# A change to a kernel

A Trainium2 kernel in Tile. Each change is traced through the code before it is run; then its result is given, and at the end why.

## The inputs

From the reference program:

~~~python
D_MODEL = 1024
BATCH = 1
SEQ = 512
DEPTH = 2
N_MIXERS = 2
N_A_LAYERS = (DEPTH + 1) // 2
N_B_LAYERS = DEPTH // 2
DIL_CONFIGS = ((128, 1), (512, 4), (2048, 16))
N_GROUPS = len(DIL_CONFIGS)
A_HEADS = 8
A_HEAD_DIM = 128
A_WIDTH = A_HEADS * A_HEAD_DIM
A_QKV_COLS = 3 * N_GROUPS * A_WIDTH
B_HEADS = 8
Q_LORA = 256
KV_LORA = 128
NOPE_DIM = 128
ROPE_DIM = 64
V_DIM = 128
QK_DIM = NOPE_DIM + ROPE_DIM
B_IN_COLS = Q_LORA + KV_LORA + ROPE_DIM
D_FF = 4 * D_MODEL
ROPE_THETA = 10000.0
EPS = 1e-6
Q_BLOCK = 128
NEG_FILL = -1e30
kernel_name = "hybrid_dilated_mla_encoder"
_drawn_inputs = setup_inputs
def setup_inputs(seed: int = 0) -> dict:
    key = jax.random.key(seed)
    ks = jax.random.split(key, 16)
    def w(k, shape, fan_in):
        return jax.random.normal(k, shape, jnp.float32) * (fan_in ** -0.5)
    def gain(k, shape):
        return 1.0 + 0.05 * jax.random.normal(k, shape, jnp.float32)
    return {
        "x": jax.random.normal(ks[0], (BATCH, SEQ, D_MODEL), jnp.float32),
        "norm_mix": gain(ks[1], (DEPTH, D_MODEL)),
        "norm_ffn": gain(ks[2], (DEPTH, D_MODEL)),
        "a_w_qkv": w(ks[3], (N_A_LAYERS, D_MODEL, A_QKV_COLS), D_MODEL),
        "a_q_gain": gain(ks[4], (N_A_LAYERS, N_GROUPS, A_HEAD_DIM)),
        "a_k_gain": gain(ks[5], (N_A_LAYERS, N_GROUPS, A_HEAD_DIM)),
        "a_w_o": w(ks[6], (N_A_LAYERS, A_WIDTH, D_MODEL), A_WIDTH),
        "b_w_in": w(ks[7], (N_B_LAYERS, D_MODEL, B_IN_COLS), D_MODEL),
        "b_q_a_gain": gain(ks[8], (N_B_LAYERS, Q_LORA)),
        "b_w_qb": w(ks[9], (N_B_LAYERS, Q_LORA, B_HEADS * QK_DIM), Q_LORA),
        "b_kv_a_gain": gain(ks[10], (N_B_LAYERS, KV_LORA)),
        "b_w_kvb": w(ks[11], (N_B_LAYERS, KV_LORA, B_HEADS * (NOPE_DIM + V_DIM)), KV_LORA),
        "b_q_gain": gain(ks[12], (N_B_LAYERS, QK_DIM)),
        "b_k_gain": gain(ks[13], (N_B_LAYERS, QK_DIM)),
        "b_w_o": w(ks[14], (N_B_LAYERS, B_HEADS * V_DIM, D_MODEL), B_HEADS * V_DIM),
        "ffn_w1": w(jax.random.fold_in(ks[15], 0), (DEPTH, D_MODEL, D_FF), D_MODEL),
        "ffn_w2": w(jax.random.fold_in(ks[15], 1), (DEPTH, D_FF, D_MODEL), D_FF),
    }
def setup_inputs(seed=0):
    import zlib
    import numpy as np
    out = dict(_drawn_inputs(seed))
    spreads = {}
    factors = {'norm_mix': 3.711,
     'a_q_gain': 8.0,
     'a_k_gain': 8.0,
     'b_q_a_gain': 8.0,
     'b_kv_a_gain': 4.39,
     'b_q_gain': 8.0,
     'b_k_gain': 8.0}
    for name, (base, spread) in spreads.items():
        noise = np.random.default_rng([zlib.crc32(name.encode()), seed]).standard_normal(out[name].shape)
        drawn = base * np.exp(spread * noise) if base else spread * noise
        out[name] = __import__('jax').numpy.asarray(drawn.astype(out[name].dtype))
    for name, factor in factors.items():
        out[name] = (out[name] * factor).astype(out[name].dtype)
    return out
~~~

## The kernel

This version passes the check below. Parts that the changes do not touch are left out, as marked.

~~~python
import math
from contextlib import ExitStack
import numpy as np
import concourse.bass as bass
import concourse.tile as tile
from concourse import mybir
from concourse._compat import with_exitstack
F32 = mybir.dt.float32
F32R = mybir.dt.float32r
AF = mybir.ActivationFunctionType
ALU = mybir.AluOpType
AX = mybir.AxisListType
PSUM = bass.MemoryType.PSUM
P = 128
S = 512
NT = S // P
D = 1024
KD = D // P
NG = 3
HA = 8
HB = 8
DH = 128
QL, KVL, RD = 256, 128, 64
QKD = DH + RD
# ... lines 25 to 29 left out
SCALE_B = 1.0 / math.sqrt(QKD)
# ... lines 31 to 35 left out
C_COSA = C_SINB + NT * 32
C_SINA = C_COSA + NT * 64
# ... lines 38 to 45 left out
C_KEEP = C_COSA
# ... lines 47 to 70 left out
def encoder_kernel(ctx: ExitStack, tc: tile.TileContext, x, norm_mix, norm_ffn, a_w_qkv, a_q_gain, a_k_gain,
# ... lines 72 to 74 left out
    V, A, G, PE = nc.vector, nc.scalar, nc.gpsimd, nc.tensor
    uid = [0]
    def nm(s):
        uid[0] += 1
        return f"{s}_{uid[0]}"
    x_v = x[0].rearrange("(m r) d -> m r d", r=NT)
    out_v = out[0].rearrange("(m r) d -> m r d", r=NT)
    cpool = ctx.enter_context(tc.tile_pool(name="cpool", bufs=1))
    big = ctx.enter_context(tc.tile_pool(name="big", bufs=1))
    wp = ctx.enter_context(tc.tile_pool(name="wp", bufs=4))
    gp = ctx.enter_context(tc.tile_pool(name="gp", bufs=1))
    st = ctx.enter_context(tc.tile_pool(name="st", bufs=6))
    acc_p = ctx.enter_context(tc.tile_pool(name="acc_p", bufs=4, space=PSUM))
# ... lines 88 to 94 stand in the diff
    def transpose(o, i):
        PE.transpose(o, i, ident)
    def rstd_of(ss, n, dim, name):
        v = st.tile([P, 8], F32, tag="rs_v", name=nm("rs_v"))
        G.tensor_scalar(v[:, :n], ss, 1.0 / dim, EPS, op0=ALU.mult, op1=ALU.add)
# ... lines 100 to 118 stand in the diff
        kt0 = 0
        for gi, g in enumerate(groups):
# ... lines 121 to 143 stand in the diff
            return [(ah, hi[:, :n], sl), (ah, lo[:, :n], sl), (al, hi[:, :n], sl)]
        return mm
# ... lines 146 to 154 stand in the diff
        for half in range(2):
            tp = tp_p.tile([P, 512], F32, tag="tp", name=nm("tp"))
            for j in range(4):
                transpose(tp[:, j * P:(j + 1) * P], xn[:, (half * 4 + j) * P:(half * 4 + j + 1) * P])
            hi = hT[:, half * 4:half * 4 + 4, 0, r * P:(r + 1) * P]
            lo = hT[:, half * 4:half * 4 + 4, 1, r * P:(r + 1) * P]
            tv = tp.rearrange("p (k t) -> p k t", k=4)
            A.activation(hi, tv, AF.Copy)
            V.tensor_tensor(lo, tv, hi.bitcast(F32), op=ALU.subtract)
    def gain_table(src, n, name):
        t = gp.tile([P, D], F32, tag="gain", name=nm(name))
        nc.sync.dma_start(t[:, :n], src.partition_broadcast(P))
        return t
    def new_hT():
# ... lines 169 to 182 stand in the diff
            tc.tile_pool(name="adram", bufs=2, space=bass.MemoryType.DRAM) as ad:
        ca = ap_.tile([P, C_ALL - C_KEEP], F32, name="ca")
        nc.sync.dma_start(ca, consts[:, C_KEEP:C_ALL])
        def cc(a, b):
            return ca[:, a - C_KEEP:b - C_KEEP]
        cosA = cc(C_COSA, C_SINA).rearrange("p (r d) -> p r d", r=NT)
        sinA = cc(C_SINA, C_M1).rearrange("p (r d) -> p r d", r=NT)
        m1, m2 = cc(C_M1, C_M2), cc(C_M2, C_M0)
        m0 = cc(C_M0, C_SEL).rearrange("p (i k) -> p i k", i=NT)
        sel, r4, sel2, i4 = cc(C_SEL, C_R4), cc(C_R4, C_SEL2), cc(C_SEL2, C_I4), cc(C_I4, C_ALL)
# ... lines 193 to 210 stand in the diff
                a4 = acc.rearrange("p (c d) -> p c d", c=4)
                a5 = acc.rearrange("p (t h d) -> p t h d", t=2, h=2)
                ss = st.tile([P, 8], F32, tag="qss", name=nm("qss"))
                junk = aw.tile([P, P], F32, tag="junk", name=nm("junk"), bufs=1)
                for c in range(4):
                    A.activation(junk, a4[:, c], AF.Square, accum_out=ss[:, c:c + 1])
                t1 = aw.tile([P, 4, DH], F32, tag="t1", name=nm("t1"))
                t2 = aw.tile([P, 4, DH], F32, tag="t2", name=nm("t2"))
                t15 = t1.rearrange("p (t h) d -> p t h d", t=2)
                t25 = t2.rearrange("p (t h) d -> p t h d", t=2)
                V.tensor_tensor(t15, a5, cosg[g][:, r].unsqueeze(2).broadcast_to([P, 2, 2, DH]), op=ALU.mult)
                for hf in range(2):
                    o_ = 64 - hf * 64
                    V.tensor_tensor(t25[:, :, :, hf * 64:hf * 64 + 64], a5[:, :, :, o_:o_ + 64],
                                    sing[g][:, r, :, o_:o_ + 64].unsqueeze(2).broadcast_to([P, 2, 2, 64]),
                                    op=ALU.mult)
                rs = rstd_of(ss[:, 0:4], 4, DH, "qrs")
                G.tensor_tensor(t1, t1, t2, op=ALU.add)
                G.tensor_tensor(t1, t1, rs.unsqueeze(2).broadcast_to([P, 4, DH]), op=ALU.mult)
                tp = tp_p.tile([P, 512], F32, tag="tp", name=nm("tp"))
                for c in range(4):
                    transpose(tp[:, c * P:(c + 1) * P], t1[:, c])
                tv = tp.rearrange("p (c t) -> p c t", c=4)
                if g == 0:
                    dst = qkT.rearrange("p c (m r) -> p c m r", r=NT)[:, :, :, r]
# ... lines 236 to 243 stand in the diff
                for part in range(2 if g == 0 else 1):
                    sc = sc_p.tile([P, 512], F32, tag="sc", name=nm("sc"))
                    pt = Pt[g][h]
                    if g == 0:
                        for ii in range(2):
                            i = 2 * part + ii
                            q_i = qT[:, i * P:(i + 1) * P]
                            PE.matmul(sc[:, ii * 256:ii * 256 + 128], lhsT=q_i, rhs=kT[:, i * P:(i + 1) * P],
                                      start=True, stop=True)
                            base, step = SEG_A[i], SEG_B[i] - SEG_A[i]
                            for s_, off in ((0, SEG_A[i]), (1, SEG_B[i])):
                                PE.matmul(sc[:, ii * 256 + 128 + 64 * s_:ii * 256 + 192 + 64 * s_], lhsT=q_i,
# ... lines 256 to 276 left out
            vt = aw.tile([P, NT, NG, DH], F32, tag="vt", name=nm("vt"))
            def evac(r, acc):
                A.activation(vt[:, r], acc[:, :384].rearrange("p (g d) -> p g d", g=NG), AF.Copy)
# ... lines 280 to 289 left out
            ps = sc_p.tile([P, 512], F32, tag="sc", name=nm("scm"))
# ... lines 291 to 295 left out
            mx = st.tile([P, 2, NT], F32, tag="mx", name=nm("mx"), bufs=2)
# ... lines 297 to 315 left out
            ps2 = sc_p.tile([P, 512], F32, tag="sc", name=nm("scm"))
# ... lines 317 to 324 left out
        def pv(b, h, Pt, vt, v0n, v0c):
            pts = []
            for g in (1, 2):
                tp = tp_p.tile([P, 512], F32, tag="tp", name=nm("tp"))
                for r in range(NT):
                    transpose(tp[:, r * P:(r + 1) * P], Pt[g][h][:, r])
                pT = aw.tile([P, 512], F32, tag="pT", name=nm("pT"), bufs=4)
                V.tensor_copy(pT, tp)
                pts.append(pT)
            for part in range(2):
                tp = tp_p.tile([P, 512], F32, tag="tp", name=nm("tp"))
                for i in range(NT):
                    transpose(tp[:, i * P:(i + 1) * P], Pt[0][h][:, i, part * P:(part + 1) * P])
                pT = aw.tile([P, 512], F32, tag="pT", name=nm("pT"), bufs=4)
# ... lines 339 to 341 left out
            o = sc_p.tile([P, 512], F32, tag="sc", name=nm("sco"))
            ov = o.rearrange("p (r m) -> p r m", r=NT)
            for r in range(NT):
                for g in (1, 2):
                    PE.matmul(o[:, r * P:(r + 1) * P], lhsT=vt[:, r, g], rhs=pts[g - 1][:, r * P:(r + 1) * P],
                              start=(r == 0 and g == 1), stop=False, skip_group_check=True)
            for i in range(NT):
                for part, vv in ((0, v0n), (1, v0c)):
                    PE.matmul(ov[:, :, 32 * i:32 * i + 32], lhsT=vv[:, i, h], rhs=pts[2 + part][:, i * P:(i + 1) * P],
                              start=False, stop=(i == NT - 1 and part == 1), skip_group_check=True)
            V.tensor_copy(oT[:, 2 * b + h], o)
        for b in range(HA // 2):
# ... lines 354 to 361 stand in the diff
            v0c = ap_.tile([P, NT, 2, DH], F32, tag="v0c", name=nm("v0c"))
            nc.sync.dma_start(v0n, vd.rearrange("(i p) (h d) -> p i h d", p=P, h=2))
# ... lines 364 to 369 stand in the diff
    def project(oT_hl, w, resid, gain_src, hT_n, pool, g_name):
        gain = gain_table(gain_src, D, g_name)
        for c in range(2):
            def evac(r, acc, c=c):
                sl = resid[:, r, 512 * c:512 * c + 512]
                V.tensor_tensor(sl, sl, acc, op=ALU.add)
                if c == 1:
                    norm_tile(r, resid[:, r], gain, hT_n, pool)
            run_block(w_units(w, 512 * c, 512), [1, 1, 1, 1] if c == 0 else [4], 512, act_stationary(oT_hl, 512), evac)
    def mlp(w1, w2, hT_m, resid, pool, done):
        for half in range(2):
            a2 = pool.tile([P, 16, 2, S], F32R, tag="a2", name=nm("a2"))
# ... lines 382 to 401 stand in the diff
                    V.tensor_tensor(sl, sl, acc, op=ALU.add)
                    if half == 1 and c == 1:
                        done(r)
# ... lines 405 to 419 stand in the diff
        def done0(r):
# ... lines 421 to 435 stand in the diff
            gn = bp.tile([P, 2], F32, name="gn")
            for t, src in enumerate((b_q_gain, b_k_gain)):
                nc.sync.dma_start(gr[:, t], src[0, DH:QKD].partition_broadcast(P))
                nc.sync.dma_start(gn[:, t:t + 1], src[0, 0:DH].unsqueeze(1))
            cgB = bp.tile([P, NT, 2, RD], F32, name="cgB")
            sgB = bp.tile([P, NT, 2, RD], F32, name="sgB")
            for t in range(2):
                for hf in range(2):
                    gb = gr[:, t, hf * 32:hf * 32 + 32].unsqueeze(1).broadcast_to([P, NT, 32])
                    G.tensor_tensor(cgB[:, :, t, hf * 32:hf * 32 + 32], cosB, gb, op=ALU.mult)
                    G.tensor_tensor(sgB[:, :, t, hf * 32:hf * 32 + 32], sinB, gb, op=ALU.mult)
            G.tensor_scalar(sgB[:, :, :, 32:64], sgB[:, :, :, 32:64], -1.0, None, op0=ALU.mult)
            cT = bp.tile([P, 3, 2, S], F32R, name="cT")
            krr = bp.tile([P, NT, RD], F32, name="krr")
            ssr = bp.tile([P, NT], F32, name="ssr")
            def evac_lat(r, acc):
                junk = bw.tile([P, QL], F32, tag="junkb", name=nm("junkb"), bufs=1)
                ss = st.tile([P, 8], F32, tag="lss", name=nm("lss"))
                A.activation(junk, acc[:, 0:QL], AF.Square, accum_out=ss[:, 0:1])
                A.activation(junk[:, 0:KVL], acc[:, QL:QL + KVL], AF.Square, accum_out=ss[:, 1:2])
                A.activation(junk[:, 0:RD], acc[:, 384:448], AF.Square, accum_out=ssr[:, r:r + 1])
                v = st.tile([P, 8], F32, tag="rs_v", name=nm("rs_v"))
                G.tensor_scalar(v[:, 0:1], ss[:, 0:1], 1.0 / QL, EPS, op0=ALU.mult, op1=ALU.add)
                G.tensor_scalar(v[:, 1:2], ss[:, 1:2], 1.0 / KVL, EPS, op0=ALU.mult, op1=ALU.add)
                rs = st.tile([P, 8], F32, tag="lrs", name=nm("lrs"))
                G.tensor_tensor(rs[:, 0:2], v[:, 0:2], nhalf[:, 0:2], op=ALU.pow)
                cn = bw.tile([P, QL + KVL], F32, tag="cn", name=nm("cn"))
                V.scalar_tensor_tensor(cn[:, 0:QL], acc[:, 0:QL], rs[:, 0:1], gl[:, 0:QL], op0=ALU.mult, op1=ALU.mult)
                V.scalar_tensor_tensor(cn[:, QL:384], acc[:, QL:384], rs[:, 1:2], gl[:, QL:384], op0=ALU.mult,
                                       op1=ALU.mult)
                t2 = bw.tile([P, RD], F32, tag="kr2", name=nm("kr2"))
                V.tensor_tensor(krr[:, r], acc[:, 384:448], cgB[:, r, 1], op=ALU.mult)
                V.tensor_tensor(t2[:, 0:32], acc[:, 416:448], sgB[:, r, 1, 32:64], op=ALU.mult)
                V.tensor_tensor(t2[:, 32:64], acc[:, 384:416], sgB[:, r, 1, 0:32], op=ALU.mult)
                G.tensor_tensor(krr[:, r], krr[:, r], t2, op=ALU.add)
                tp = tp_p.tile([P, 512], F32, tag="tp", name=nm("tp"))
                for j in range(3):
                    transpose(tp[:, j * P:(j + 1) * P], cn[:, j * P:(j + 1) * P])
                tv = tp[:, :384].rearrange("p (k t) -> p k t", k=3)
# ... lines 475 to 578 stand in the diff
        with tc.tile_pool(name="bn", bufs=1, reuse_waits="tile") as bn:
            project(oB, b_w_o[0], resid, norm_ffn[1:2, :].rearrange("o d -> (o d)"), hT, bn, "g_ffn1")
    with tc.tile_pool(name="mlp1", bufs=1, reuse_waits="tile") as mp:
        mlp(ffn_w1[1], ffn_w2[1], hT, resid, mp, lambda r: nc.sync.dma_start(out_v[:, r, :], resid[:, r]))
_INS = ['x', 'norm_mix', 'norm_ffn', 'a_w_qkv', 'a_q_gain', 'a_k_gain', 'a_w_o', 'b_w_in', 'b_q_a_gain', 'b_w_qb',
        'b_kv_a_gain', 'b_w_kvb', 'b_q_gain', 'b_k_gain', 'b_w_o', 'ffn_w1', 'ffn_w2']
_OUTS = [((1, 512, 1024), 'float32')]
def kernel(**inputs):
    import numpy as _np
    import concourse.bacc as _bacc
    import concourse.tile as _tile
    from concourse import mybir as _mybir
    from concourse.bass_utils import run_bass_kernel_spmd as _run
    nc = _bacc.Bacc("TRN2", target_bir_lowering=False, num_devices=1)
    arrays, args = {}, []
    for name in _INS:
        a = _np.ascontiguousarray(inputs[name])
        arrays[f"in_{name}_dram"] = a
        args.append(nc.dram_tensor(f"in_{name}_dram", a.shape, _mybir.dt.from_np(a.dtype), kind="ExternalInput").ap())
    c = shape_constants()
    arrays["in_consts_dram"] = c
    args.append(nc.dram_tensor("in_consts_dram", c.shape, _mybir.dt.from_np(c.dtype), kind="ExternalInput").ap())
# ... lines 601 to 607 stand in the diff
    return got[0]
~~~

## The check

Each version is built for the chip and then run in the instruction-level simulator with its race detector on. The run must end, and the outputs must be finite and agree with the reference within bounds. A version can fail by a data race, a semaphore race, a deadlock, NaN or inf, wrong values, a read of memory that it has not written, or a refusal by the build. The simulator fills memory that was never written with NaN and refuses most reads of bytes that still belong to an earlier tile. Tile gives a tile its slot at its first write; tiles of one tag take their slots in the order in which the code first writes them, while other ready work may be reordered; a deadlock over slots is found when the kernel is built.

## Change 1, to the kernel above

~~~diff
--- before.py
+++ after.py
@@ -88,7 +88,6 @@
     tp_p = ctx.enter_context(tc.tile_pool(name="tp_p", bufs=2, space=PSUM))
     sc_p = ctx.enter_context(tc.tile_pool(name="sc_p", bufs=2, space=PSUM))
     ck = cpool.tile([P, C_KEEP], F32, name="ck")
-    nc.sync.dma_start(ck, consts[:, 0:C_KEEP])
     ident = ck[:, C_ID:C_ID + P]
     nhalf = cpool.tile([P, 8], F32, name="nhalf")
     V.memset(nhalf, -0.5)
@@ -100,19 +99,25 @@
         r = st.tile([P, 8], F32, tag=name, name=nm(name))
         G.tensor_tensor(r[:, :n], v[:, :n], nhalf[:, :n], op=ALU.pow)
         return r[:, :n]
-    def load_unit(src, nk, dims, n):
+    early = {}
+    def load_raw(src, nk, dims, n):
         raw = wp.tile([P, 2, 512], F32, tag="raw", name=nm("raw"), bufs=3)
-        hi = wp.tile([P, 2, 512], F32R, tag="whi", name=nm("whi"))
-        lo = wp.tile([P, 2, 512], F32R, tag="wlo", name=nm("wlo"))
         dst = raw[:, :nk, :n]
         if dims:
             dst = dst.rearrange("p k (t c) -> p k t c", t=dims)
-        for k in range(nk):
-            nc.sync.dma_start(dst[:, k], src[:, k])
+            for k in range(nk):
+                nc.sync.dma_start(dst[:, k], src[:, k])
+        else:
+            nc.sync.dma_start(dst, src)
+        return raw
+    def load_unit(src, nk, dims, n, key=None):
+        raw = early.pop(key) if key in early else load_raw(src, nk, dims, n)
+        hi = wp.tile([P, 2, 512], F32R, tag="whi", name=nm("whi"))
+        lo = wp.tile([P, 2, 512], F32R, tag="wlo", name=nm("wlo"))
         A.activation(hi[:, :nk, :n], raw[:, :nk, :n], AF.Copy)
         V.tensor_tensor(lo[:, :nk, :n], raw[:, :nk, :n], hi[:, :nk, :n].bitcast(F32), op=ALU.subtract)
         return hi, lo, nk
-    def run_block(units, groups, n, mm, evac, outs=NT):
+    def run_block(units, groups, n, mm, evac, outs=NT, name=None, halves=1):
         accs = [acc_p.tile([P, 512], F32, tag="acc", name=nm("acc")) for _ in range(outs)]
         total = sum(u[1] for u in units)
         ui = 0
@@ -121,23 +126,24 @@
             loaded = []
             for _ in range(g):
                 src, nk, dims = units[ui]
-                loaded.append(load_unit(src, nk, dims, n))
+                loaded.append(load_unit(src, nk, dims, n, (name, ui)))
                 ui += 1
             nkt = 0
-            for o in range(outs):
-                kt = kt0
-                for hi, lo, nk in loaded:
-                    for j in range(nk):
-                        for p_i, (lt, rt, oc) in enumerate(mm(o, kt, hi[:, j], lo[:, j])):
-                            PE.matmul(accs[o][:, oc], lhsT=lt, rhs=rt, start=(kt == 0 and p_i == 0),
-                                      stop=(kt == total - 1 and p_i % 3 == 2))
-                        kt += 1
-                nkt = kt
-                if gi == len(groups) - 1:
-                    evac(o, accs[o])
+            for hv in range(halves):
+                for o in range(outs):
+                    kt = kt0
+                    for hi, lo, nk in loaded:
+                        for j in range(nk):
+                            for p_i, (lt, rt, oc) in enumerate(mm(o, kt, hi[:, j], lo[:, j], hv)):
+                                PE.matmul(accs[o][:, oc], lhsT=lt, rhs=rt, start=(kt == 0 and p_i == 0 and hv == 0),
+                                          stop=(kt == total - 1 and p_i == 2), skip_group_check=halves > 1)
+                            kt += 1
+                    nkt = kt
+                    if gi == len(groups) - 1 and hv == halves - 1:
+                        evac(o, accs[o])
             kt0 = nkt
     def act_stationary(hT, n):
-        def mm(r, kt, hi, lo):
+        def mm(r, kt, hi, lo, hv):
             ah = hT[:, kt, 0, r * P:(r + 1) * P]
             al = hT[:, kt, 1, r * P:(r + 1) * P]
             sl = slice(0, n)
@@ -146,9 +152,9 @@
     def w_units(w, n0, n):
         v = w.rearrange("(k p) c -> p k c", p=P)
         return [(v[:, k:k + 2, n0:n0 + n], 2, None) for k in range(0, v.shape[1], 2)]
-    def norm_tile(r, src, gain_b, hT, pool):
+    def norm_tile(r, src, gain_b, hT, pool, xn_bufs=2):
         ss = st.tile([P, 8], F32, tag="nss", name=nm("nss"))
-        xn = pool.tile([P, D], F32, tag="xn", name=nm("xn"), bufs=2)
+        xn = pool.tile([P, D], F32, tag="xn", name=nm("xn"), bufs=xn_bufs)
         A.activation(xn, src, AF.Square, accum_out=ss[:, 0:1])
         rs = rstd_of(ss[:, 0:1], 1, D, "nrs")
         V.scalar_tensor_tensor(xn, src, rs, gain_b, op0=ALU.mult, op1=ALU.mult)
@@ -169,14 +175,28 @@
         return big.tile([P, KD, 2, S], F32R, tag="hT", name=nm("hT"))
     hT = new_hT()
     x16 = ctx.enter_context(tc.tile_pool(name="x16", bufs=1))
-    gain_b = gain_table(norm_mix[0:1, :].rearrange("o d -> (o d)"), D, "g_mix0")
-    with tc.tile_pool(name="n0", bufs=1, reuse_waits="tile") as n0:
-        for r in range(NT):
-            xt = n0.tile([P, D], F32, tag="xt", name=nm("xt"), bufs=4)
-            nc.sync.dma_start(xt, x_v[:, r, :])
-            norm_tile(r, xt, gain_b, hT, n0)
     w6 = a_w_qkv[0].rearrange("(k p) (t g h d) -> p k t g (h d)", p=P, t=3, g=NG, h=HA)
     w7 = a_w_qkv[0].rearrange("(k p) (t g h d) -> p k t g h d", p=P, t=3, g=NG, h=HA)
+    def qk_units(b, g):
+        return [(w6[:, k:k + 2, 0:2, g, 256 * b:256 * b + 256], 2, 2) for k in range(0, KD, 2)]
+    with tc.tile_pool(name="n0", bufs=1, reuse_waits="tile") as n0:
+        xts = [n0.tile([P, D], F32, tag="xt", name=nm("xt"), bufs=4) for r in range(NT)]
+        def load_x(r):
+            for hf in range(2):
+                nc.sync.dma_start(xts[r][:, 512 * hf:512 * hf + 512], x_v[:, r, 512 * hf:512 * hf + 512])
+        def load_w0(k):
+            early[("first", k)] = load_raw(*qk_units(0, 0)[k], 512)
+        load_x(0)
+        nc.sync.dma_start(ck, consts[:, 0:C_KEEP])
+        gain_b = gain_table(norm_mix[0:1, :].rearrange("o d -> (o d)"), D, "g_mix0")
+        load_w0(0)
+        load_x(1)
+        load_w0(1)
+        load_x(2)
+        load_x(3)
+        load_w0(2)
+        for r in range(NT):
+            norm_tile(r, xts[r], gain_b, hT, n0)
     oT = x16.tile([P, HA, S], F32, tag="x16", name="oT")
     with tc.tile_pool(name="apool", bufs=1, reuse_waits="tile") as ap_, \
             tc.tile_pool(name="aw", bufs=2, reuse_waits="tile") as aw, \
@@ -193,18 +213,17 @@
         gqk = ap_.tile([P, 2, NG * DH], F32, name="gqk")
         for t, src in enumerate((a_q_gain, a_k_gain)):
             nc.sync.dma_start(gqk[:, t, :], src[0].rearrange("g d -> (g d)").partition_broadcast(P))
-        cosg, sing = [], []
-        for g in range(NG):
+        cosg, sing = {}, {}
+        def tables(g):
             cg = ap_.tile([P, NT, 2, DH], F32, name=f"cosg{g}")
             sg = ap_.tile([P, NT, 2, DH], F32, name=f"sing{g}")
             for t in range(2):
                 for hf in range(2):
                     gb = gqk[:, t, g * DH + hf * 64:g * DH + hf * 64 + 64].unsqueeze(1).broadcast_to([P, NT, 64])
-                    G.tensor_tensor(cg[:, :, t, hf * 64:hf * 64 + 64], cosA, gb, op=ALU.mult)
-                    G.tensor_tensor(sg[:, :, t, hf * 64:hf * 64 + 64], sinA, gb, op=ALU.mult)
-            G.tensor_scalar(sg[:, :, :, 64:128], sg[:, :, :, 64:128], -1.0, None, op0=ALU.mult)
-            cosg.append(cg)
-            sing.append(sg)
+                    V.tensor_tensor(cg[:, :, t, hf * 64:hf * 64 + 64], cosA, gb, op=ALU.mult)
+                    V.scalar_tensor_tensor(sg[:, :, t, hf * 64:hf * 64 + 64], sinA, -1.0 if hf else 1.0, gb,
+                                           op0=ALU.mult, op1=ALU.mult)
+            cosg[g], sing[g] = cg, sg
         def qk_block(b, g, Pt, stats, first):
             qkT = aw.tile([P, 4, S], F32, tag="qkT", name=nm("qkT"))
             def evac(r, acc):
@@ -236,8 +255,8 @@
                 else:
                     dst = qkT[:, :, r * P:(r + 1) * P]
                 A.activation(dst, tv, AF.Copy)
-            units = [(w6[:, k:k + 2, 0:2, g, 256 * b:256 * b + 256], 2, 2) for k in range(0, KD, 2)]
-            run_block(units, [4] if first else [1] * 4, 512, act_stationary(hT, 512), evac)
+            run_block(qk_units(b, g), [4] if first else [1] * 4, 512, act_stationary(hT, 512), evac,
+                      name="first" if first else None)
             m, den, nb = stats
             for h in range(2):
                 qT, kT = qkT[:, h], qkT[:, 2 + h]
@@ -354,8 +373,14 @@
             Pt = [[ap_.tile([P, NT, 256 if g == 0 else P], F32, tag=f"P{g}{h}", name=nm("P")) for h in range(2)]
                   for g in range(NG)]
             stats = [st.tile([P, NG, 2, NT], F32, tag=f"stat{j}", name=nm("stat"), bufs=2) for j in range(3)]
-            for g in range(NG):
-                qk_block(b, g, Pt, stats, b == 0 and g == 0)
+            def qk_all():
+                for g in range(NG):
+                    if b == 0:
+                        tables(g)
+                    qk_block(b, g, Pt, stats, b == 0 and g == 0)
+            last = b == HA // 2 - 1
+            if not last:
+                qk_all()
             vd = ad.tile([S, 2 * DH], F32, tag="vd", name=nm("vd"))
             vts = [v_block(b, h, vd) for h in range(2)]
             v0n = ap_.tile([P, NT, 2, DH], F32, tag="v0n", name=nm("v0n"))
@@ -364,6 +389,9 @@
             for i in range(NT):
                 for s_, off in ((0, SEG_A[i]), (1, SEG_B[i])):
                     nc.sync.dma_start(v0c[64 * s_:64 * s_ + 64, i], vd[off:off + 64, :].rearrange("p (h d) -> p h d", h=2))
+            if last:
+                qk_all()
+                oA = new_hT()
             merge(stats, Pt)
             for h in range(2):
                 pv(b, h, Pt, vts[h], v0n, v0c)
@@ -382,20 +410,19 @@
             for grp in range(4):
                 c0 = (half * 4 + grp) * 512
                 first = half == 0 and grp == 0
-                def mm(o, kt, hi, lo, split=first):
+                def mm(o, kt, hi, lo, hv, n=256 if first else 512):
                     wh, wl = hi[:, o * P:(o + 1) * P], lo[:, o * P:(o + 1) * P]
-                    sl = slice(0, 512)
-                    hh, hl = hT_m[:, kt, 0, :], hT_m[:, kt, 1, :]
+                    sl = slice(hv * n, hv * n + n)
+                    hh, hl = hT_m[:, kt, 0, sl], hT_m[:, kt, 1, sl]
                     return [(wh, hh, sl), (wh, hl, sl), (wl, hh, sl)]
                 def evac(o, acc, grp=grp):
                     f = grp * 4 + o
-                    rl = pool.tile([P, S], F32, tag="rl", name=nm("rl"), bufs=3)
+                    rl = pool.tile([P, S], F32, tag="rl", name=nm("rl"), bufs=2)
                     A.activation(rl, acc, AF.Relu)
                     A.activation(a2[:, f, 0], rl, AF.Square)
-                    sq = pool.tile([P, S], F32, tag="sq", name=nm("sq"), bufs=2)
-                    V.tensor_tensor(sq, rl, rl, op=ALU.mult)
-                    V.tensor_tensor(a2[:, f, 1], sq, a2[:, f, 0].bitcast(F32), op=ALU.subtract)
-                run_block(w_units(w1, c0, 512), [1] * 4, 512, mm, evac)
+                    V.tensor_tensor(rl, rl, rl, op=ALU.mult)
+                    V.tensor_tensor(a2[:, f, 1], rl, a2[:, f, 0].bitcast(F32), op=ALU.subtract)
+                run_block(w_units(w1, c0, 512), [4] if first else [1] * 4, 512, mm, evac, halves=2 if first else 1)
             for c in range(2):
                 def evac(r, acc, c=c):
                     sl = resid[:, r, 512 * c:512 * c + 512]
@@ -405,15 +432,16 @@
                 run_block(w_units(w2[2048 * half:2048 * half + 2048, :], 512 * c, 512),
                           [1] * 4 + [4] if half == 1 and c == 1 else [1] * 8, 512, act_stationary(a2, 512), evac)
     resid = None
+    h1p = tc.tile_pool(name="h1p", bufs=1, reuse_waits="tile")
+    h1 = h1p.__enter__()
+    hT = h1.tile([P, KD, 2, S], F32R, name="hT_f0")
     with tc.tile_pool(name="mo", bufs=1, reuse_waits="tile") as mo:
-        oA = mo.tile([P, HA, 2, S], F32R, name="oA")
         for h in range(HA):
             A.activation(oA[:, h, 0], oT[:, h], AF.Copy)
             V.tensor_tensor(oA[:, h, 1], oT[:, h], oA[:, h, 0].bitcast(F32), op=ALU.subtract)
         resid = x16.tile([P, NT, D], F32, tag="x16", name="resid")
         for r in range(NT):
             nc.sync.dma_start(resid[:, r], x_v[:, r, :])
-        hT = new_hT()
         project(oA, a_w_o[0], resid, norm_ffn[0:1, :].rearrange("o d -> (o d)"), hT, mo, "g_ffn0")
     with tc.tile_pool(name="mlp0", bufs=1, reuse_waits="tile") as mp:
         state = {}
@@ -421,15 +449,16 @@
             if r == 0:
                 state["g"] = gain_table(norm_mix[1:2, :].rearrange("o d -> (o d)"), D, "g_mix1")
                 state["hT"] = new_hT()
-            norm_tile(r, resid[:, r], state["g"], state["hT"], mp)
+            norm_tile(r, resid[:, r], state["g"], state["hT"], mp, xn_bufs=1)
         mlp(ffn_w1[0], ffn_w2[0], hT, resid, mp, done0)
+    h1p.__exit__(None, None, None)
     hT = state["hT"]
     if True:
         with tc.tile_pool(name="bpool", bufs=1, reuse_waits="tile") as bp, \
                 tc.tile_pool(name="bw", bufs=2, reuse_waits="tile") as bw:
             cosB = ck[:, C_COSB:C_SINB].rearrange("p (r d) -> p r d", r=NT)
             sinB = ck[:, C_SINB:C_COSA].rearrange("p (r d) -> p r d", r=NT)
-            gl = bp.tile([P, QL + KVL], F32, name="gl")
+            gl = gp.tile([P, D], F32, tag="gain", name="gl")
             nc.sync.dma_start(gl[:, 0:QL], b_q_a_gain[0].partition_broadcast(P))
             nc.sync.dma_start(gl[:, QL:QL + KVL], b_kv_a_gain[0].partition_broadcast(P))
             gr = bp.tile([P, 2, RD], F32, name="gr")
@@ -475,104 +504,163 @@
                 hi, lo = cT[:, :, 0, r * P:(r + 1) * P], cT[:, :, 1, r * P:(r + 1) * P]
                 A.activation(hi, tv, AF.Copy)
                 V.tensor_tensor(lo, tv, hi.bitcast(F32), op=ALU.subtract)
-            run_block(w_units(b_w_in[0], 0, 448), [4], 448, act_stationary(hT, 448), evac_lat)
-            oB = new_hT()
-            for b in range(HB // 2):
-                qn = bw.tile([P, 2, 2, S], F32R, tag="qn", name=nm("qn"))
-                kn = bw.tile([P, 2, 2, S], F32R, tag="kn", name=nm("kn"))
-                qr = bw.tile([P, 2, S], F32R, tag="qr", name=nm("qr"))
-                kr = bw.tile([P, 2, 2, S], F32R, tag="kr", name=nm("kr"))
-                vt = bw.tile([P, NT, 2, DH], F32, tag="vb", name=nm("vb"))
-                rq = bw.tile([P, NT, 2], F32, tag="rqs", name=nm("rqs"))
-                def evac_q(r, acc):
-                    a3 = acc[:, :384].rearrange("p (h d) -> p h d", h=2)
-                    junk = bw.tile([P, QL], F32, tag="junkb", name=nm("junkb"), bufs=1)
-                    ss = st.tile([P, 8], F32, tag="qss", name=nm("qss"))
-                    for h in range(2):
-                        A.activation(junk[:, 0:QKD], a3[:, h], AF.Square, accum_out=ss[:, h:h + 1])
-                    rs = rstd_of(ss[:, 0:2], 2, QKD, "qrs")
-                    G.tensor_scalar(rq[:, r], rs, SCALE_B, None, op0=ALU.mult)
-                    qs = bw.tile([P, 2, DH], F32, tag="qs", name=nm("qs"), bufs=1)
-                    A.activation(qs, a3[:, :, 0:DH], AF.Copy)
-                    rt = bw.tile([P, 2, RD], F32, tag="rt", name=nm("rt"), bufs=1)
-                    r2 = bw.tile([P, 2, RD], F32, tag="r2", name=nm("r2"), bufs=1)
-                    V.tensor_tensor(rt, a3[:, :, DH:QKD], cgB[:, r, 0].unsqueeze(1).broadcast_to([P, 2, RD]), op=ALU.mult)
-                    for hf in range(2):
-                        o_ = 32 - 32 * hf
-                        V.tensor_tensor(r2[:, :, hf * 32:hf * 32 + 32], a3[:, :, DH + o_:DH + o_ + 32],
-                                        sgB[:, r, 0, o_:o_ + 32].unsqueeze(1).broadcast_to([P, 2, 32]), op=ALU.mult)
-                    rd = bw.tile([P, 2, 2, RD], F32, tag="rd", name=nm("rd"), bufs=1)
-                    G.tensor_tensor(rd[:, :, 0], rt, r2, op=ALU.add)
-                    G.tensor_copy(rd[:, :, 1], rd[:, :, 0])
+            wq = b_w_qb[0].rearrange("(k p) c -> p k c", p=P)
+            wkv = b_w_kvb[0].rearrange("(k p) c -> p k c", p=P)
+            def new_pair(p):
+                d = {"p": p}
+                d["qn"] = [bw.tile([P, 2, 2, P], F32R, tag=f"qn{r}", name=nm("qn"), bufs=1) for r in range(NT)]
+                d["qr"] = [bw.tile([P, 2, P], F32R, tag=f"qr{r}", name=nm("qr"), bufs=1) for r in range(NT)]
+                d["kn"] = bw.tile([P, 2, 2, S], F32R, tag="kn", name=nm("kn"), bufs=2)
+                d["kr"] = bw.tile([P, 2, 2, S], F32R, tag="kr", name=nm("kr"), bufs=2)
+                d["v"] = bw.tile([P, NT, 2, DH], F32, tag="vb", name=nm("vb"), bufs=2)
+                d["rq"] = bw.tile([P, NT, 2], F32, tag="rqs", name=nm("rqs"), bufs=2)
+                d["wq"] = load_unit(wq[:, :, 384 * p:384 * p + 384], 2, None, 384)
+                d["wkv"] = load_unit(wkv[:, :, 512 * p:512 * p + 512], 1, None, 512)
+                return d
+            def proj(d, which, r, k0, n):
+                hi, lo, nk = d[which]
+                acc = acc_p.tile([P, 512], F32, tag="acc", name=nm("acc"))
+                sl = slice(r * P, (r + 1) * P)
+                for j in range(nk):
+                    for i, (c, w) in enumerate(((0, hi), (0, lo), (1, hi))):
+                        PE.matmul(acc[:, :n], lhsT=cT[:, k0 + j, c, sl], rhs=w[:, j, :n], start=(j == 0 and i == 0),
+                                  stop=(j == nk - 1 and i == 2))
+                return acc
+            def q_chunk(d, r):
+                acc = proj(d, "wq", r, 0, 384)
+                a3 = acc[:, :384].rearrange("p (h d) -> p h d", h=2)
+                junk = bw.tile([P, QL], F32, tag="junkb", name=nm("junkb"), bufs=1)
+                ss = st.tile([P, 8], F32, tag="qss", name=nm("qss"))
+                for h in range(2):
+                    A.activation(junk[:, 0:QKD], a3[:, h], AF.Square, accum_out=ss[:, h:h + 1])
+                rs = rstd_of(ss[:, 0:2], 2, QKD, "qrs")
+                G.tensor_scalar(d["rq"][:, r], rs, SCALE_B, None, op0=ALU.mult)
+                qs = bw.tile([P, 2, DH], F32, tag="qs", name=nm("qs"), bufs=2)
+                A.activation(qs, a3[:, :, 0:DH], AF.Copy)
+                rt = bw.tile([P, 2, RD], F32, tag="rt", name=nm("rt"))
+                r2 = bw.tile([P, 2, RD], F32, tag="r2", name=nm("r2"))
+                V.tensor_tensor(rt, a3[:, :, DH:QKD], cgB[:, r, 0].unsqueeze(1).broadcast_to([P, 2, RD]), op=ALU.mult)
+                for hf in range(2):
+                    o_ = 32 - 32 * hf
+                    V.tensor_tensor(r2[:, :, hf * 32:hf * 32 + 32], a3[:, :, DH + o_:DH + o_ + 32],
+                                    sgB[:, r, 0, o_:o_ + 32].unsqueeze(1).broadcast_to([P, 2, 32]), op=ALU.mult)
+                rd = bw.tile([P, 2, 2, RD], F32, tag="rd", name=nm("rd"), bufs=2)
+                G.tensor_tensor(rd[:, :, 0], rt, r2, op=ALU.add)
+                G.tensor_copy(rd[:, :, 1], rd[:, :, 0])
+                def part2():
                     tp = tp_p.tile([P, 512], F32, tag="tp", name=nm("tp"))
                     for h in range(2):
                         transpose(tp[:, h * P:(h + 1) * P], qs[:, h])
                         transpose(tp[:, (2 + h) * P:(3 + h) * P], rd[:, h].rearrange("p c d -> p (c d)"))
                     tv = tp.rearrange("p (c t) -> p c t", c=4)
-                    sl = slice(r * P, (r + 1) * P)
-                    A.activation(qn[:, :, 0, sl], tv[:, 0:2], AF.Copy, scale=gn[:, 0:1])
-                    V.scalar_tensor_tensor(qn[:, :, 1, sl], tv[:, 0:2], gn[:, 0:1], qn[:, :, 0, sl].bitcast(F32),
+                    qn, qr = d["qn"][r], d["qr"][r]
+                    A.activation(qn[:, :, 0], tv[:, 0:2], AF.Copy, scale=gn[:, 0:1])
+                    V.scalar_tensor_tensor(qn[:, :, 1], tv[:, 0:2], gn[:, 0:1], qn[:, :, 0].bitcast(F32),
                                            op0=ALU.mult, op1=ALU.subtract)
-                    A.activation(qr[:, :, sl], tv[:, 2:4], AF.Copy)
-                    V.tensor_tensor(qr[64:128, :, sl], tv[64:128, 2:4], qr[64:128, :, sl].bitcast(F32), op=ALU.subtract)
-                def evac_kv(r, acc):
-                    a4 = acc.rearrange("p (h c d) -> p h c d", h=2, c=2)
-                    junk = bw.tile([P, QL], F32, tag="junkb", name=nm("junkb"), bufs=1)
-                    ss = st.tile([P, 8], F32, tag="kss", name=nm("kss"))
-                    for h in range(2):
-                        A.activation(junk[:, 0:DH], a4[:, h, 0], AF.Square, accum_out=ss[:, h:h + 1])
-                    G.tensor_tensor(ss[:, 0:2], ss[:, 0:2], ssr[:, r:r + 1].broadcast_to([P, 2]), op=ALU.add)
-                    rs = rstd_of(ss[:, 0:2], 2, QKD, "krs")
-                    A.activation(vt[:, r], a4[:, :, 1], AF.Copy)
-                    ks = bw.tile([P, 2, DH], F32, tag="ks", name=nm("ks"), bufs=1)
-                    V.tensor_tensor(ks, a4[:, :, 0], rs.unsqueeze(2).broadcast_to([P, 2, DH]), op=ALU.mult)
-                    kd = bw.tile([P, 2, 2, RD], F32, tag="kd", name=nm("kd"), bufs=1)
-                    for h in range(2):
-                        G.tensor_scalar(kd[:, h], krr[:, r].unsqueeze(1).broadcast_to([P, 2, RD]), rs[:, h:h + 1], None,
-                                        op0=ALU.mult)
+                    A.activation(qr, tv[:, 2:4], AF.Copy)
+                    V.tensor_tensor(qr[64:128], tv[64:128, 2:4], qr[64:128].bitcast(F32), op=ALU.subtract)
+                return part2
+            def kv_chunk(d, r):
+                acc = proj(d, "wkv", r, 2, 512)
+                a4 = acc.rearrange("p (h c d) -> p h c d", h=2, c=2)
+                junk = bw.tile([P, QL], F32, tag="junkb", name=nm("junkb"), bufs=1)
+                ss = st.tile([P, 8], F32, tag="kss", name=nm("kss"))
+                for h in range(2):
+                    A.activation(junk[:, 0:DH], a4[:, h, 0], AF.Square, accum_out=ss[:, h:h + 1])
+                G.tensor_tensor(ss[:, 0:2], ss[:, 0:2], ssr[:, r:r + 1].broadcast_to([P, 2]), op=ALU.add)
+                rs = rstd_of(ss[:, 0:2], 2, QKD, "krs")
+                A.activation(d["v"][:, r], a4[:, :, 1], AF.Copy)
+                ks = bw.tile([P, 2, DH], F32, tag="ks", name=nm("ks"), bufs=2)
+                V.tensor_tensor(ks, a4[:, :, 0], rs.unsqueeze(2).broadcast_to([P, 2, DH]), op=ALU.mult)
+                kd = bw.tile([P, 2, 2, RD], F32, tag="kd", name=nm("kd"), bufs=2)
+                for h in range(2):
+                    G.tensor_scalar(kd[:, h], krr[:, r].unsqueeze(1).broadcast_to([P, 2, RD]), rs[:, h:h + 1], None,
+                                    op0=ALU.mult)
+                def part2():
                     tp = tp_p.tile([P, 512], F32, tag="tp", name=nm("tp"))
                     for h in range(2):
                         transpose(tp[:, h * P:(h + 1) * P], ks[:, h])
                         transpose(tp[:, (2 + h) * P:(3 + h) * P], kd[:, h].rearrange("p c d -> p (c d)"))
                     tv = tp.rearrange("p (c t) -> p c t", c=4)
                     sl = slice(r * P, (r + 1) * P)
+                    kn, kr = d["kn"], d["kr"]
                     A.activation(kn[:, :, 0, sl], tv[:, 0:2], AF.Copy, scale=gn[:, 1:2])
                     V.scalar_tensor_tensor(kn[:, :, 1, sl], tv[:, 0:2], gn[:, 1:2], kn[:, :, 0, sl].bitcast(F32),
                                            op0=ALU.mult, op1=ALU.subtract)
                     A.activation(kr[:, :, 0, sl], tv[:, 2:4], AF.Copy)
                     V.tensor_tensor(kr[:, :, 1, sl], tv[:, 2:4], kr[:, :, 0, sl].bitcast(F32), op=ALU.subtract)
-                wq = b_w_qb[0].rearrange("(k p) c -> p k c", p=P)
-                wkv = b_w_kvb[0].rearrange("(k p) c -> p k c", p=P)
-                cq, ckv = cT[:, 0:2], cT[:, 2:3]
-                run_block([(wq[:, :, 384 * b:384 * b + 384], 2, None)], [1], 384, act_stationary(cq, 384), evac_q)
-                run_block([(wkv[:, :, 512 * b:512 * b + 512], 1, None)], [1], 512, act_stationary(ckv, 512), evac_kv)
-                for h in range(2):
-                    pT = [bw.tile([P, S], F32, tag=f"pT{j}", name=nm("pT"), bufs=1) for j in range(NT)]
-                    for r in range(NT):
-                        sl = slice(r * P, (r + 1) * P)
-                        sc = sc_p.tile([P, 512], F32, tag="sc", name=nm("sc"))
-                        ops = [(qn[:, h, 0, sl], kn[:, h, 0]), (qn[:, h, 0, sl], kn[:, h, 1]),
-                               (qn[:, h, 1, sl], kn[:, h, 0]), (qr[:, h, sl], kr[:, h, 0]), (qr[:, h, sl], kr[:, h, 1])]
-                        for i, (lt, rt) in enumerate(ops):
-                            PE.matmul(sc, lhsT=lt, rhs=rt, start=(i == 0), stop=(i == 4))
-                        mx = st.tile([P, 4], F32, tag="bmx", name=nm("bmx"))
-                        V.tensor_reduce(mx[:, 0:1], sc, axis=AX.X, op=ALU.max)
-                        V.tensor_scalar(mx[:, 1:2], mx[:, 0:1], rq[:, r, h:h + 1], -1.0, op0=ALU.mult, op1=ALU.mult)
-                        pe = bw.tile([P, S], F32, tag="pe", name=nm("pe"), bufs=3)
-                        A.activation(pe, sc, AF.Exp, bias=mx[:, 1:2], scale=rq[:, r, h:h + 1], accum_out=mx[:, 2:3])
-                        V.reciprocal(mx[:, 3:4], mx[:, 2:3])
-                        G.tensor_scalar(pe, pe, mx[:, 3:4], None, op0=ALU.mult)
-                        tp = tp_p.tile([P, 512], F32, tag="tp", name=nm("tp"))
-                        for j in range(NT):
-                            transpose(tp[:, j * P:(j + 1) * P], pe[:, j * P:(j + 1) * P])
-                        for j in range(NT):
-                            eng = V.tensor_copy if j % 2 else A.copy
-                            eng(pT[j][:, sl], tp[:, j * P:(j + 1) * P])
-                    o = sc_p.tile([P, 512], F32, tag="sc", name=nm("sco"))
+                return part2
+            def score(d, h, r):
+                qn, qr, kn, kr = d["qn"][r], d["qr"][r], d["kn"], d["kr"]
+                rq = d["rq"][:, r, h:h + 1]
+                sc = sc_p.tile([P, 512], F32, tag="sc", name=nm("sc"))
+                ops = [(qn[:, h, 0], kn[:, h, 0]), (qn[:, h, 0], kn[:, h, 1]), (qn[:, h, 1], kn[:, h, 0]),
+                       (qr[:, h], kr[:, h, 0]), (qr[:, h], kr[:, h, 1])]
+                for i, (lt, rt) in enumerate(ops):
+                    PE.matmul(sc, lhsT=lt, rhs=rt, start=(i == 0), stop=(i == 4))
+                mx = st.tile([P, 4], F32, tag="bmx", name=nm("bmx"))
+                V.tensor_reduce(mx[:, 0:1], sc, axis=AX.X, op=ALU.max)
+                V.tensor_scalar(mx[:, 1:2], mx[:, 0:1], rq, -1.0, op0=ALU.mult, op1=ALU.mult)
+                pe = bw.tile([P, S], F32, tag="pe", name=nm("pe"), bufs=3)
+                A.activation(pe, sc, AF.Exp, bias=mx[:, 1:2], scale=rq, accum_out=mx[:, 2:3])
+                V.reciprocal(mx[:, 3:4], mx[:, 2:3])
+                G.tensor_scalar(pe, pe, mx[:, 3:4], None, op0=ALU.mult)
+                def part2(pT):
+                    tp = tp_p.tile([P, 512], F32, tag="tp", name=nm("tp"))
                     for j in range(NT):
-                        PE.matmul(o, lhsT=vt[:, j, h], rhs=pT[j], start=(j == 0), stop=(j == NT - 1))
-                    A.activation(oB[:, 2 * b + h, 0], o, AF.Copy)
-                    V.tensor_tensor(oB[:, 2 * b + h, 1], o, oB[:, 2 * b + h, 0].bitcast(F32), op=ALU.subtract)
+                        transpose(tp[:, j * P:(j + 1) * P], pe[:, j * P:(j + 1) * P])
+                    tv = tp.rearrange("p (j t) -> p j t", j=NT)
+                    dst = pT[:, :, r * P:(r + 1) * P]
+                    if r % 2:
+                        A.activation(dst, tv, AF.Copy)
+                    else:
+                        V.tensor_copy(dst, tv)
+                return part2
+            def pv_b(d, h, pT):
+                o = acc_p.tile([P, 512], F32, tag="acc", name=nm("acco"))
+                for j in range(NT):
+                    PE.matmul(o, lhsT=d["v"][:, j, h], rhs=pT[:, j], start=(j == 0), stop=(j == NT - 1))
+                hh = 2 * d["p"] + h
+                A.activation(oB[:, hh, 0], o, AF.Copy)
+                V.tensor_tensor(oB[:, hh, 1], o, oB[:, hh, 0].bitcast(F32), op=ALU.subtract)
+            late = []
+            def evac_lat2(r, acc):
+                evac_lat(r, acc)
+                if r == 0:
+                    late.append(new_pair(0))
+                late.append(kv_chunk(late[0], r))
+                late.append(q_chunk(late[0], r))
+                if len(late) > 3:
+                    late.pop(1)()
+                    late.pop(1)()
+            run_block(w_units(b_w_in[0], 0, 448), [4], 448, act_stationary(hT, 448), evac_lat2)
+            oB = new_hT()
+            cur = late.pop(0)
+            for f in late:
+                f()
+            pend, tail, nxt = [], [], None
+            for s_ in range(HB * NT + 2):
+                p, h, r = s_ // 8, s_ // 4 % 2, s_ % 4
+                if s_ < HB * NT:
+                    if h == 0 and r == 0 and p:
+                        cur = nxt
+                    if h == 0 and r == 0 and p + 1 < HB // 2:
+                        nxt = new_pair(p + 1)
+                    pend.append((cur, h, r, score(cur, h, r)))
+                    if p + 1 < HB // 2:
+                        tail.append((kv_chunk, q_chunk)[h](nxt, r))
+                if len(tail) > 1 or (tail and r == 3 and h == 1):
+                    tail.pop(0)()
+                    if r == 3 and h == 1:
+                        while tail:
+                            tail.pop(0)()
+                if s_ >= 2:
+                    d, h2, r2, f = pend.pop(0)
+                    if r2 == 0:
+                        pT = bw.tile([P, NT, S], F32, tag="pT", name=nm("pT"))
+                    f(pT)
+                    if r2 == 3:
+                        pv_b(d, h2, pT)
     bh = ctx.enter_context(tc.tile_pool(name="bh", bufs=1, reuse_waits="tile"))
     hT = bh.tile([P, KD, 2, S], F32R, name="hT_f1")
     if True:
@@ -601,7 +689,7 @@
     for i, (shape, dtype) in enumerate(_OUTS):
         dt = _mybir.dt.from_np(_np.dtype(dtype))
         args.append(nc.dram_tensor(f"out_{i}_dram", shape, dt, kind="ExternalOutput").ap())
-    with _tile.TileContext(nc) as tc:
+    with _tile.TileContext(nc, schedule_with_timeline_sim=True) as tc:
         encoder_kernel(tc, *args)
     r = _run(nc, [arrays], core_ids=[0])
     got = tuple(r.results[0][f"out_{i}_dram"] for i in range(len(_OUTS)))
~~~

### Trace

1. The hunks, in order.
   - Head: the `ck` load moves to later.
   - `load_raw`/`load_unit`/`run_block`: `raw` (3 slots) splits from `whi`/`wlo`, an `early` dict appears, and `halves` wraps the `o` loop. The accumulators are tag `acc`, 4 PSUM slots.
   - `act_stationary`, `norm_tile`: an `hv` parameter and `xn_bufs`.
   - `n0`: four `xt` tiles, loads interleaved with three early weight loads.
   - `tables(g)`: built on VectorE, per group, when `b == 0`.
   - `qk_block`: units from `qk_units`, named "first" once.
   - Last `b`: V blocks precede `qk_all`; `oA = new_hT()` in `big`.
   - `mlp`: two column halves for the first block; `sq` is removed.
   - `h1p`: 32 KiB pool for `hT_f0`, closed after `mlp0`.
   - `gl` moves to tag `gain`.
   - The latent-attention part becomes a software pipeline with `new_pair`, `proj`, chunks and `evac_lat2`.
   - `schedule_with_timeline_sim=True`.

2. Head and early loads. `ck` is written by `nc.sync.dma_start(ck, consts[:, 0:C_KEEP])` before `norm_tile` calls `transpose`, the first visible read of `ident`. `nhalf` keeps its memset. Each `xts[r]` receives columns 0–511 and 512–1023, so all 1024 are written. `early` holds ("first",0), ("first",1) and ("first",2). The first `run_block` has units 0..3: the first three are popped and unit 3 calls `load_raw`. Does the fourth `raw` lock up on 3 slots? Raw 0 is released by its own Copy and subtract, which need only `whi` and `wlo` slots 0; it closes. Other calls use key `(None, ui)`, absent from `early`.

3. `run_block` flags. With `halves == 1`, `start` falls on kt 0, product 0, and `stop` on the last kt, `p_i == 2`; `mm` returns three products, so the end is reached. With `halves == 2`, half 0 sets the start flag on columns 0–255. Half 1 starts without it on columns 256–511 of the same bank. The Trainium skill's PSUM page says `first_mm` clears the written bits of the whole bank, and a later matmul without it overwrites where the bit is clear. Those columns are untouched by half 0, so their first product overwrites and the rest add. Evacuation waits for `hv == halves - 1`. This closes.

4. `tables`. For `hf = 1` the scalar is -1.0 on columns 64–127, which equals the removed negation of `sg[:, :, :, 64:128]`. All operands are SBUF, starting at partition 0. `tables(g)` precedes `qk_block(b, g)` at b = 0, and later `b` reuse the dicts.

5. Last `b` in A. At b = 3, `v_block` and `qk_all` are the readers of `hT`, and `oA = new_hT()` follows both. `oA` is first written in `mo`, after `oT` is full. `resid` takes the `x16` slot after the last read of `oT`. `hT_f0` lies in `h1`; `project` reads `oA` and writes `hT_f0`, so no shared slot forms a cycle. In `mlp0`, `new_hT()` takes the slot of `oA`, read last in `project`.

6. `mlp`: `V.tensor_tensor(rl, rl, rl, op=ALU.mult)` follows the ScalarE Square read of `rl`; Tile orders the write after that read. The next subtract reads the squared value. It closes.

7. Space in the latent part, by the printed tiles, per partition.
   - Base: `big` 32768, `wp` 12288 + 16384 + 16384 = 45056, `gp` 4096, `x16` 16384, together 98304.
   - `bp`: 512 + 32 + 2048 + 2048 + 12288 + 1024 + 32 = 17984.
   - `bw`: junkb 1024, cn 3072, kr2 512, qn 8192, qr 4096, kn 16384, kr 16384, vb 8192, rqs 64, qs 2048, rt 1024, r2 1024, rd 2048, ks 2048, kd 2048, pe 6144, pT 16384, together 90688.
   - Sum: 206976, against about 212992.
   - `ck`, `nhalf` and the visible `st` tags add roughly 4 KB, if `ck` is 384 columns. The width of `ck` and some `st` tags are left out, so this total cannot be settled exactly; the printed part fits with little spare.

8. `gl` in tag `gain`, one slot. The previous tenant `state["g"]` is last read in `done0`, before `gl` is written. The next, `g_ffn1`, comes after the last `evac_lat`. No cycle.

9. Latent block, first trip. The call is `run_block(w_units(b_w_in[0], 0, 448), [4], 448, act_stationary(hT, 448), evac_lat2)`. KD is 8, so there are four units of two k tiles, and `[4]` loads all four before any matmul. `whi` and `wlo` come from `wp`, declared `bufs=4`, with no `bufs` of their own. All four slots of each tag are then held. Every unit is read by the matmuls of every `o`, 0 to 3, so the first release of a `whi` slot comes after the matmuls into `accs[3]`.

10. What runs between o = 0 and o = 1? Since `gi == len(groups) - 1` holds at gi = 0, `evac(0, accs[0])` is traced at once, before the matmuls of o = 1. `evac_lat2` at r = 0 does `late.append(new_pair(0))`, which calls `load_unit` for `wq` and then `wkv`: the fifth and sixth `whi`/`wlo` tiles. Their first write, `A.activation(hi[:, :nk, :n], ...)`, needs slots still held by `b_w_in` units 0 and 1. These wait for the matmuls of o = 1, 2 and 3. Is that only a delay, since those matmuls need no new weights?

11. The accumulators decide. `accs` are four `tile()` calls, but a slot is given at first write. Written order on tag `acc`: `accs[0]`, then the tile of `kv_chunk(late[0], 0)` made in `proj`, then the tile of `q_chunk(late[0], 0)`, then `accs[1]`. Four slots exist, so space is not the obstacle; the order is. The second tile's first write is `PE.matmul(acc[:, :n], lhsT=cT[...], rhs=w[:, j, :n], ...)` with `w` from `d["wkv"]`. It cannot be issued until `wkv` has `whi`.

12. The cycle, link by link.
    - `accs[1]` may be first written only after the kv tile, as tiles of one tag keep the written order.
    - The kv tile waits for the `wkv` hi tile.
    - That tile waits for a `whi` slot, the sixth request on four, behind the `wq` tile.
    - The slot is released only after the matmuls into `accs[1]`, `accs[2]` and `accs[3]` have read units 0 and 1.
    
    Could reordering of ready work break it? Moving the o = 1 matmuls ahead would first write `accs[1]` before the kv tile, which the tag order forbids. `raw` is no escape: its three slots free themselves, and the blocked resource is `whi`/`wlo`. The loop is closed on every schedule.

13. Remaining places, briefly. In the steady loop `new_pair` takes two of four `whi` slots with no block of four in flight. `tail` holds at most two `part2` closures, while `qs`, `rd`, `ks` and `kd` have two slots each. `pT` is made at r2 = 0 and read at r2 = 3 by `pv_b`. `qn{r}` has one slot: pair p+1's row r is written in `part2` traced after `score(cur, 1, r)`. No other fault appears there.

14. Weighing. The cycle in step 12 is certain and is met while the kernel is being built, before any data is simulated. The space total of step 7 is the only rival and the printed bytes fit. The forecast is a deadlock over slots between tags `whi`/`wlo` and `acc`, found at the build.

Verdict before the run: it deadlocks (chance of passing: 4 in 100).

### Result

The version deadlocked.

~~~text
DeadlockException: Deadlock detected!
Tile whi_1277_7769 (needed by I-7771, InstActivation from kernel.py::117) is waiting for a slot of tag 'whi' of pool 'wp' (bufs=4); all of that tag's slots are held by whi_1246_7685, whi_1249_7691, whi_1252_7697, whi_1255_7703.
Tile g_ffn1_1790_9685 (needed by I-9686, InstDMACopy from kernel.py::172) is waiting for a slot of tag 'gain' of pool 'gp' (bufs=1); all of that tag's slots are held by gl_7656.
Tile raw_1391_8194 (needed by I-8195, InstDMACopy from kernel.py::111) is waiting for a slot of tag 'raw' of pool 'wp' (bufs=3); all of that tag's slots are held by raw_1276_7767, raw_1279_7773, raw_1388_8188.
If the tiles on a line above must be live at the same time, raise bufs= for their tag or give some of them another tag.
  line 692, in kernel: with _tile.TileContext(nc, schedule_with_timeline_sim=True) as tc:
~~~

## Trying a fix

Step 12 found this fault. `whi_1277_7769` is the `wq` hi tile; `whi_1246_7685` to `whi_1255_7703` are the four `b_w_in` units. The `gain` and `raw` lines are followers. Two free `whi`/`wlo` slots and all `accs` written beforehand break this cycle; regrouping supplies both without space.

~~~diff
--- before.py
+++ after.py
@@ -634,5 +634,5 @@
                     late.pop(1)()
                     late.pop(1)()
-            run_block(w_units(b_w_in[0], 0, 448), [4], 448, act_stationary(hT, 448), evac_lat2)
+            run_block(w_units(b_w_in[0], 0, 448), [2, 2], 448, act_stationary(hT, 448), evac_lat2)
             oB = new_hT()
             cur = late.pop(0)
~~~

The first group writes all four `accs` and releases units 0 and 1; the second holds two slots while `wq` and `wkv` take the others, four in all. Chunk accumulators then wait only for evacuations. The remaining risks are the tight space of step 7 and `vb`, whose third tile is written before `pv_b` is traced for the first; no tag order closes that into a cycle. A pass is likely. Chance of passing: 80 in 100.

The patched version deadlocked.

~~~text
DeadlockException: Deadlock detected!
Tile whi_1796_9693 (needed by I-9695, InstActivation from kernel.py::117) is waiting for a slot of tag 'whi' of pool 'wp' (bufs=4); all of that tag's slots are held by whi_1512_8615, whi_1515_8621, whi_1638_9059, whi_1641_9065.
Tile raw_1804_9781 (needed by I-9782, InstDMACopy from kernel.py::111) is waiting for a slot of tag 'raw' of pool 'wp' (bufs=3); all of that tag's slots are held by raw_1795_9691, raw_1798_9721, raw_1801_9751.
Tile vb_1509_8611 (needed by I-8651, InstActivation from kernel.py::572) is waiting for a slot of tag 'vb' of pool 'bw' (bufs=2); all of that tag's slots are held by vb_1274_7801, vb_1386_8186.
Tile sc_1566_8812 (needed by I-8813, InstMatmult from kernel.py::600) is waiting for a slot of tag 'sc' of pool 'sc_p' (bufs=2); all of that tag's slots are held by sc_1541_8717, sc_1554_8765.
[cut]
~~~

### A second try, on top of the first

The first fault is gone; another shows, which it hid and step 13 missed. `vb_1509_8611` is pair 2's V tile; pairs 0 and 1 hold both `vb` slots. Pair 0's is freed by `pv_b` at `s_` = 9, traced after that step's tail. Tile orders accesses by two engines to one PSUM tile's bank, so in `kv_chunk` the VectorE write of `ks` follows the blocked ScalarE copy into `d["v"]`. The tail's `tp` tile waits for `ks`; the next `tp`, for score 7, waits behind it and `pv_b` behind that. Held `pe` tiles explain `sc_1541` and `sc_1554`; the `whi` and `raw` lines follow. The message is cut. A repair must free `ks` from the V copy; swapping them costs no space, unlike a third `vb` slot.

~~~diff
--- before.py
+++ after.py
@@ -570,7 +570,7 @@
                 G.tensor_tensor(ss[:, 0:2], ss[:, 0:2], ssr[:, r:r + 1].broadcast_to([P, 2]), op=ALU.add)
                 rs = rstd_of(ss[:, 0:2], 2, QKD, "krs")
-                A.activation(d["v"][:, r], a4[:, :, 1], AF.Copy)
                 ks = bw.tile([P, 2, DH], F32, tag="ks", name=nm("ks"), bufs=2)
                 V.tensor_tensor(ks, a4[:, :, 0], rs.unsqueeze(2).broadcast_to([P, 2, DH]), op=ALU.mult)
+                A.activation(d["v"][:, r], a4[:, :, 1], AF.Copy)
                 kd = bw.tile([P, 2, 2, RD], F32, tag="kd", name=nm("kd"), bufs=2)
                 for h in range(2):
~~~

With `ks` first, the tail and score 7 run while the V copy waits. Two `kv_chunk` accumulators stay held; the `pv_b` one is third on four slots, so pair 0's `vb` slot is freed. Values do not change. The `qn`, `qr`, `kn`, `kr` and `rqs` slots are reused only after reads traced earlier. What remains is a cycle behind the cut or the space of step 7; a pass is likely. Chance of passing: 82 in 100.

The patched version passed the check.

The pass bears out the swap: without it the loop deadlocked, with it the build and check pass, though not run on a chip. The patch cures both faults. It gives up loading all four `b_w_in` units before the first matmul, and the V copy now follows `ks`. The first try's forecast that "no tag order closes that into a cycle" was false: order on `tp` closed one. Its claim that a repair also needs all `accs` written beforehand is too strict. By the code, two free slots of `whi` and of `wlo` alone let `wq` and `wkv` be written, so the kv tile is written and `accs[1]` follows. The second try's "must" is too strict: by the code a third `vb` slot would open its cycle too, if 4096 bytes per partition were first freed elsewhere. Neither was run. The regrouping was not run with step 12's order on `acc` tested apart.

## Why change 1 failed

Tiles of one tag are first written in code order, the rule that the check states, and a slot returns only after its tile's last use. Before the change, `evac_lat` took no weight tile and the pair's weights were loaded after the block, so the group of four never had to give up a slot midway.

The second cycle needs one more rule: Tile orders accesses by two engines to one bank of a PSUM tile as the code writes them. That made the `ks` write wait for a V copy that it does not use. The V copy stood before `ks` in the old `evac_kv` too. It was harmless there, because each pair's V tile was written after the products of all earlier pairs had been traced. The pipeline writes pair p+2's V tile one step ahead of the last `pv_b` of pair p. The message does not name the `ks` and `tp` links; the code gives them, and the run with the swapped lines bears them out.

On a chip. The build stops while the instructions are being ordered, so no program exists and nothing reaches a chip.

The trace in hindsight. Steps 9 to 12 decided the first fault, and the run after the regrouping, in which that wait is gone, bears them out. One clause of step 12 is false: the three `raw` slots do not free themselves, because each is released only after its Copy into a `whi` tile and the subtract that follows. The cycle does not rest on that clause. The link through `acc` order follows from the code but is not named by the message. Step 13 is wrong that no other fault appears in the steady loop: it left out tag `vb`, whose third tile is asked for before `pv_b` has last read the first. Step 7's printed bytes recount to 206976. Its allowance for `ck` and `st` rests on left-out lines, but the patched version changes no tile's size and builds, so the space suffices.

To carry over. When an evacuation callback is made to load weights or take accumulators, check whether its caller, which holds slots of those tags for matmuls written later, leaves as many free as the callback takes before those matmuls. List the first writes per tag in code order, and look for a release that lies behind the new request. In a software pipeline do the same for every tag, and count the order between two engines on one PSUM bank as a link.
